# A change to a kernel

A Trainium2 kernel in Tile for eight cores. Each change is traced through the code before it is run; then its result is given, and at the end why.

## The inputs

From the reference program:

~~~python
D_MODEL = 1024
BATCH = 1
SEQ = 1024
DEPTH = 1
D_MIX = D_MODEL
D_SSM = D_MIX // 2
SSM_GROUP = 16
N_SSM_GROUPS = D_SSM // SSM_GROUP
SSM_STATE = 64
N_DIR = 2
D_FOURIER = D_MIX - D_SSM
N_FOURIER_HEADS = 4
FOURIER_HEAD_DIM = D_FOURIER // N_FOURIER_HEADS
D_FF = 2816
CONV_WIDTH = 3
RMS_EPS = 1e-6
DT_MIN = 1e-3
DT_MAX = 1e-1
kernel_name = "hymba_style_s5_fnet_convffn_encoder"
_drawn_inputs = setup_float32
def setup_float32(seed: int = 0) -> dict:
    key = jax.random.key(0)
    ks = jax.random.split(key, 24)
    f32 = jnp.float32
    G, P, H = N_SSM_GROUPS, SSM_STATE, SSM_GROUP
    def nrm(k, shape, scale):
        return jax.random.normal(k, shape, f32) * scale
    x = jax.random.normal(ks[0], (BATCH, SEQ, D_MODEL), f32)
    g_mix = 1.0 + nrm(ks[1], (DEPTH, D_MODEL), 0.02)
    w_in = nrm(ks[2], (DEPTH, D_MODEL, D_MIX), D_MODEL ** -0.5)
    ssm_lam_re = -0.5 * jnp.exp(nrm(ks[3], (DEPTH, N_DIR, G, P), 0.05))
    n_idx = jnp.arange(P, dtype=f32)
    ssm_lam_im = math.pi * n_idx + nrm(ks[4], (DEPTH, N_DIR, G, P), 0.01)
    ssm_log_dt = jax.random.uniform(ks[5], (DEPTH, N_DIR, G), f32,
                                    math.log(DT_MIN), math.log(DT_MAX))
    b_scale = (2.0 * H) ** -0.5
    ssm_b_re = nrm(ks[6], (DEPTH, N_DIR, G, P, H), b_scale)
    ssm_b_im = nrm(ks[7], (DEPTH, N_DIR, G, P, H), b_scale)
    c_scale = P ** -0.5
    ssm_c_re = nrm(ks[8], (DEPTH, N_DIR, G, H, P), c_scale)
    ssm_c_im = nrm(ks[9], (DEPTH, N_DIR, G, H, P), c_scale)
    ssm_d = nrm(ks[10], (DEPTH, D_SSM), 1.0)
    w_glu = nrm(ks[11], (DEPTH, D_SSM, D_SSM), D_SSM ** -0.5)
    b_glu = nrm(ks[12], (DEPTH, D_SSM), 0.02)
    w_fourier = nrm(ks[13], (DEPTH, N_FOURIER_HEADS, FOURIER_HEAD_DIM, FOURIER_HEAD_DIM),
                    FOURIER_HEAD_DIM ** -0.5)
    w_out = nrm(ks[14], (DEPTH, D_MIX, D_MODEL), D_MIX ** -0.5)
    g_ffn = 1.0 + nrm(ks[15], (DEPTH, D_MODEL), 0.02)
    w_up = nrm(ks[16], (DEPTH, D_MODEL, 2 * D_FF), D_MODEL ** -0.5)
    conv_w = nrm(ks[17], (DEPTH, CONV_WIDTH, 2 * D_FF), CONV_WIDTH ** -0.5)
    conv_b = nrm(ks[18], (DEPTH, 2 * D_FF), 0.02)
    w_down = nrm(ks[19], (DEPTH, D_FF, D_MODEL), D_FF ** -0.5)
    g_final = 1.0 + nrm(ks[20], (D_MODEL,), 0.02)
    return {
        "x": x, "g_mix": g_mix, "w_in": w_in,
        "ssm_lam_re": ssm_lam_re, "ssm_lam_im": ssm_lam_im, "ssm_log_dt": ssm_log_dt,
        "ssm_b_re": ssm_b_re, "ssm_b_im": ssm_b_im, "ssm_c_re": ssm_c_re, "ssm_c_im": ssm_c_im,
        "ssm_d": ssm_d, "w_glu": w_glu, "b_glu": b_glu, "w_fourier": w_fourier,
        "w_out": w_out, "g_ffn": g_ffn, "w_up": w_up, "conv_w": conv_w, "conv_b": conv_b,
        "w_down": w_down, "g_final": g_final,
    }
def setup_float32(seed=0):
    import zlib
    import numpy as np
    out = dict(_drawn_inputs(seed))
    spreads = {}
    factors = {'g_mix': 4.707,
     'ssm_lam_re': 8.0,
     'b_glu': 8.0,
     'g_ffn': 4.033,
     'conv_b': 4.046,
     'g_final': 2.95}
    for name, (base, spread) in spreads.items():
        noise = np.random.default_rng([zlib.crc32(name.encode()), seed]).standard_normal(out[name].shape)
        drawn = base * np.exp(spread * noise) if base else spread * noise
        out[name] = __import__('jax').numpy.asarray(drawn.astype(out[name].dtype))
    for name, factor in factors.items():
        out[name] = (out[name] * factor).astype(out[name].dtype)
    return out
def setup_inputs():
    return {k: jnp.asarray(v).astype(jnp.bfloat16) for k, v in setup_float32(0).items()}
~~~

## The kernel

This version passes the check below.

~~~python
import contextlib
import math
import ml_dtypes
import numpy as np
import concourse.bass as bass
from concourse import mybir
from concourse.libnrt import get_dma_mask_from_physical
from concourse.replica_groups import PhysicalAddress, logical_to_physical_core_id
AF = mybir.ActivationFunctionType
ALU = mybir.AluOpType
BF = mybir.dt.bfloat16
F32 = mybir.dt.float32
ALL = ("core_a", "core_b", "hbm")
GROUPS = [list(range(8))]
TWO_PI = 2.0 * math.pi
NFF = 11
UPG = ((0, 2), (2, 4), (4, 6), (6, 8), (8, 11))
NOWN = 5
NEARLY = 2
EPS = 1e-6
STAGES = ((0, 32), (32, 32), (64, 32), (96, 32))
MAGIC = 12582912.0
TURN = 2.0 * math.pi * (1 - 1e-6)
C_ID, C_CC, C_SC, C_IOTA = 0, 128, 256, 384
C_END = 512
NK = 257
def input_shard_spec():
    return {
        "ssm_lam_re": (None, None, ALL, None),
        "ssm_lam_im": (None, None, ALL, None),
        "ssm_log_dt": (None, None, ALL),
        "ssm_b_re": (None, None, ALL, None, None),
        "ssm_b_im": (None, None, ALL, None, None),
        "ssm_c_re": (None, None, ALL, None, None),
        "ssm_c_im": (None, None, ALL, None, None),
        "ssm_d": (None, ALL),
    }
def _constants():
    c = np.zeros((128, C_END), np.float64)
    p = np.arange(128)
    c[:, C_ID : C_ID + 128] = np.eye(128)
    ang = 2 * np.pi * ((p[:, None] * p[None, :]) % 128) / 128
    c[:, C_CC : C_CC + 128] = np.cos(ang) / np.sqrt(128)
    c[:, C_SC : C_SC + 128] = np.sin(ang) / np.sqrt(128)
    c[:, C_IOTA : C_IOTA + 128] = p[None, :]
    tok = 8 * p[:, None] + np.arange(8)[None, :]
    k = np.arange(NK)
    ang = 2 * np.pi * ((tok[:, :, None] * k[None, None, :]) % 1024) / 1024
    cs = np.concatenate([np.cos(ang), np.sin(ang)], 2) / 32
    edge = np.zeros((2, 8, 130))
    edge[0, 1:, 0] = 1
    edge[1, :7, 129] = 1
    b = ml_dtypes.bfloat16
    return [np.ascontiguousarray(v).astype(b) for v in (c, cs, edge)]
def _route(arm, rank):
    base = arm.logical - arm.logical % 8
    dst = logical_to_physical_core_id(base + rank)
    return PhysicalAddress.from_phys(dst), get_dma_mask_from_physical(arm.pa.phys, dst)
def kernel(tc, ins, outs):
    nc = tc.nc
    V, S, G, T = nc.vector, nc.scalar, nc.gpsimd, nc.tensor
    out = outs[0]
    c_np, cs_np, ed_np = _constants()
    cst_d = nc.inline_tensor(c_np, "cst")
    cs_d = nc.inline_tensor(cs_np, "cstab")
    ed_d = nc.inline_tensor(ed_np, "edge")
    pid = nc.sync.partition_id()
    x_d = ins["x"]
    with tc.sbuf_pool(name="wp", bufs=1) as wp, tc.psum_pool(name="ps", bufs=8) as pp:
        def ps(shape, dt=F32):
            return pp.tile(shape, dt, tag="b", name="b")
        sp = wp
        def sb(shape, dt, name, pool=None):
            return (pool or sp).tile(shape, dt, name=name, tag=name)
        wup = [sb([128, 2, 8, 128 * (b - a)], BF, f"wup{a}", wp) for a, b in UPG]
        wout = sb([128, 8, 1024], BF, "wout", wp)
        wglu = sb([128, 4, 512], BF, "wglu", wp)
        cst = sb([128, C_END], BF, "cst_sb", wp)
        gfin = {w: sb([128, 8 * w], BF, f"gfin{w}", wp) for w in (32,)}
        psel = {w: sb([128, w], F32, f"psel{w}", wp) for w in (32,)}
        pall = {w: sb([128, 128 // w, w], BF, f"pall{w}", wp) for w in (32,)}
        vec = sb([128, 96], F32, "vec", wp)
        bgh = sb([128, 4], F32, "bgh", wp)
        xown = sb([128, 1024], BF, "xown", wp)
        xh = sb([128, 1024], BF, "xh", wp)
        hsel = sb([128, 130], BF, "hsel", wp)
        zz = sb([64, 8, 130], BF, "zz", wp)
        yf = sb([64, 8, 130], BF, "yf", wp)
        zP = sb([128, 4, 130], BF, "zP", wp)
        fP = sb([128, 4, 130], BF, "fP", wp)
        hid = sb([128, 128], BF, "hid", wp)
        zg = sb([128, 4, 130], BF, "zg", wp)
        gt = sb([128, 4, 130], BF, "gt", wp)
        ones = sb([128, 128], BF, "ones", wp)
        hT = sb([128, 8, 130], BF, "hT", wp)
        hg = sb([128, 8, 130], BF, "hg", wp)
        hn = sb([128, 8, 130], BF, "hn", wp)
        hp = sb([128, 8, 130], BF, "hp", wp)
        sq = sb([128, 8, 130], BF, "sq", wp)
        mhalf = sb([128, 8], F32, "mhalf", wp)
        dum = sb([128, 2], F32, "dum", wp)
        epst = sb([128, 1], F32, "epst", wp)
        ident = cst[:, C_ID : C_ID + 128]
        with tc.sbuf_pool(name="fp", bufs=1) as fp:
            sp = fp
            ET = mybir.EngineType
            man = tc.manual_schedule(engines={ET.PE, ET.DVE, ET.Activation, ET.Pool, ET.SP})
            man.__enter__()
            pst = sb([128, 128], BF, "pst")
            ld4 = sb([128, 2], BF, "ld4")
            V.memset(ones[:], 1.0)
            V.memset(pst[:], 0.0)
            V.memset(dum[:], 0.0)
            win = sb([128, 8, 512], BF, "win")
            wv = [sb([128, 4, 512], BF, f"wv{h}") for h in range(2)]
            w_in = ins["w_in"][0].rearrange("(k p) c -> p k c", p=128)
            def load_in(e, k, c):
                e.dma_start(out=wv[k // 4][:] if c else win[:, k : k + 4, :], in_=w_in[:, k : k + 4, c : c + 512])
            S.dma_start(
                out=pst[0:4, :].rearrange("g (d p) -> g d p", d=2),
                in_=ins["ssm_lam_re"][0].rearrange("d g p -> g d p"),
            )
            S.dma_start(out=ld4[64:68, :], in_=ins["ssm_log_dt"][0].rearrange("d g -> g d"))
            S.dma_start(
                out=pst[32:36, :].rearrange("g (d p) -> g d p", d=2),
                in_=ins["ssm_lam_im"][0].rearrange("d g p -> g d p"),
            )
            load_in(S, 0, 0)
            S.activation(dum[:, 0:1], dum[:, 1:2], AF.Exp)
            nc.sync.dma_start(out=cst[:], in_=cst_d[:, :])
            wf = sb([128, 4, 128], BF, "wf")
            gmx = sb([128, 8], BF, "gmx")
            pg = sb([8, 128], BF, "pg")
            G.dma_start(out=pg[:], in_=ins["g_mix"][0].rearrange("(k p) -> k p", p=128))
            bst = sb([128, 2, 4, 16], BF, "bst")
            nc.sync.dma_start(out=xown[:], in_=x_d[0, bass.ds(pid * 128, 128), :])
            load_in(nc.sync, 4, 0)
            for ri, nm in enumerate(("ssm_b_re", "ssm_b_im")):
                for d in range(2):
                    nc.sync.dma_start(
                        out=bst[64 * d : 64 * d + 64, ri],
                        in_=ins[nm][0, d].rearrange("g p h -> p g h"),
                    )
            nc.sync.dma_start(out=wf[:], in_=ins["w_fourier"][0].rearrange("g p c -> p g c"))
            load_in(nc.sync, 0, 512)
            cstg = sb([64, 2, 2, 64], BF, "cstg")
            for ri, nm in enumerate(("ssm_c_re", "ssm_c_im")):
                nc.sync.dma_start(
                    out=cstg[:, ri], in_=ins[nm][0].rearrange("d g h p -> (g h) d p")
                )
            dc1 = sb([16, 4], BF, "dc1")
            bbp = sb([128, 2, 4, 240], BF, "bbp")
            V.memset(bbp[:], 0.0)
            rep16 = sb([16, 8, 16], BF, "rep16")
            dcol = sb([128, 4], F32, "dcol")
            G.dma_start(out=dc1[:], in_=ins["ssm_d"][0].rearrange("(g h) -> h g", h=16))
            dk = sb([128, 4, 128], BF, "dk")
            cs = sb([128, 8, 2 * NK], BF, "cs")
            vB = sb([128, 128], BF, "vB")
            half = pid % 2
            cw_rows = ins["conv_w"][0].rearrange("k c -> (k c)")
            cw_rows = cw_rows.rearrange("(q s t p) -> s q t p", s=2, t=11, p=128)
            cb_rows = ins["conv_b"][0].rearrange("(q s t p) -> s q t p", s=2, t=11, p=128)
            bgl = sb([128, 4], BF, "bgl")
            V.memset(xh[:], 0.0)
            V.memset(hsel[:], 0.0)
            small = [
                (bgl[:], ins["b_glu"][0].rearrange("(p m) -> p m", m=4)),
                (hsel[0:2, :].unsqueeze(1), ed_d[:, bass.ds(pid, 1), :]),
                (xh[0:1, :], x_d[0, bass.ds((pid * 128 + 1023) % 1024, 1), :]),
                (xh[1:2, :], x_d[0, bass.ds((pid * 128 + 128) % 1024, 1), :]),
            ]
            small.append((vB[0:66, :], cw_rows[bass.ds(half, 1)].rearrange("s q t p -> (s q) t p")))
            small.append((vB[66:88, :], cb_rows[bass.ds(half, 1)].rearrange("s q t p -> (s q) t p")))
            small.append((vB[88:96, :], ins["g_ffn"][0].rearrange("(t p) -> t p", p=128)))
            def load_small(n):
                for _ in range(n):
                    o, i = small.pop(0)
                    nc.sync.dma_start(out=o, in_=i)
            wu = ins["w_up"][0].rearrange("(k p) (b s c) -> s p b k c", p=128, b=2, s=2)
            wd = ins["w_down"][0].rearrange("(s t p) c -> s t p c", s=2, p=128)
            def load_up(n, q):
                a, b = UPG[n]
                nc.sync.dma_start(
                    out=wup[n][:, q],
                    in_=wu[bass.ds(half, 1), :, q, :, 128 * a : 128 * b].rearrange("s p k c -> (s p) k c"),
                )
            V.memset(zz[:, 0, 0:1], 0.0)
            V.memset(zz[:, 7, 129:130], 0.0)
            V.memset(yf[:, 0, 0:1], 0.0)
            V.memset(yf[:, 7, 129:130], 0.0)
            V.memset(mhalf[:], -0.5)
            V.memset(epst[:], EPS)
            X = [sb([128, 4, 128], BF, f"X{r}") for r in range(2)]
            for ri in range(2):
                V.memset(X[ri][0:64, :, 0:1], 0.0)
                V.memset(X[ri][64:128, :, 127:128], 0.0)
            hpi = sb([128, 1], F32, "hpi")
            V.memset(hpi[:], 0.5 * math.pi)
            CW = [sb([128, 4, 17, 16], BF, f"CW{r}") for r in range(2)]
            for ri in range(2):
                V.memset(CW[ri][0:64, :, 0:8, :], 0.0)
                V.memset(CW[ri][64:128, :, 9:17, :], 0.0)
            NQ = 9
            ss = sb([128, 1], F32, "ss")
            rinv = sb([128, 1], F32, "rinv")
            pq = sb([128, 8, 128], BF, "pq")
            utok = sb([128, 8, 64], BF, "utok")
            sndu = sb([128, 8, 64], BF, "sndu")
            sndv = sb([128, 8, 128], BF, "sndv")
            G.tensor_copy(rep16[:], cst[0:16, C_ID : C_ID + 16].unsqueeze(1).to_broadcast([16, 8, 16]))
            w_ps = ps([128, 128])
            def keep_warm(n):
                for _ in range(n):
                    T.matmul(w_ps[:], ones[:], ones[:], start=True, stop=True)
            keep_warm(27)
            V.tensor_copy(
                pst[64:68, :].rearrange("g (d p) -> g d p", d=2),
                ld4[64:68, :].unsqueeze(2).to_broadcast([4, 2, 64]),
            )
            pps = ps([128, 128], BF)
            T.transpose(pps[:], pst[:], ident)
            keep_warm(8)
            pg_ps = ps([128, 8], BF)
            T.transpose(pg_ps[:], pg[:], cst[0:8, C_ID : C_ID + 8])
            xt_ps = [ps([128, 4, 128], BF) for _ in range(2)]
            for k in range(8):
                T.transpose(xt_ps[k // 4][:, k % 4, :], xown[:, 128 * k : 128 * k + 128], ident)
            prm = sb([128, 3, 4], F32, "prm")
            V.tensor_copy(prm[:], pps[:, 0:96].rearrange("p (k c) -> p k c", k=3)[:, :, 0:4])
            dc_ps = ps([128, 4])
            T.matmul(dc_ps[:], rep16[:].rearrange("a b c -> a (b c)"), dc1[:], start=True, stop=True)
            xT = [sb([128, 4, 128], BF, f"xT{h}") for h in range(2)]
            dt = sb([128, 4], F32, "dt")
            S.activation(dt[:], prm[:, 2, :], AF.Exp)
            lam = prm[:, 0:2, :]
            lsq = sb([128, 2, 4], F32, "lsq")
            V.tensor_mul(lsq[:], lam, lam)
            ab = sb([128, 2, 4], F32, "ab")
            den = sb([128, 4], F32, "den")
            V.tensor_mul(ab[:], lam, dt[:].unsqueeze(1).to_broadcast([128, 2, 4]))
            V.tensor_add(den[:], lsq[:, 0], lsq[:, 1])
            qio = cst[:, C_IOTA : C_IOTA + NQ].unsqueeze(2).to_broadcast([128, NQ, 4])
            aq = sb([128, NQ, 4], F32, "aq")
            V.tensor_scalar_mul(ab[:, 1, :], ab[:, 1, :], 1.0 / TWO_PI)
            V.tensor_mul(aq[:], qio, ab[:, 0, :].unsqueeze(1).to_broadcast([128, NQ, 4]))
            V.tensor_copy(gmx[:], pg_ps[:])
            for h in range(2):
                V.tensor_mul(
                    xT[h][:], xt_ps[h][:], gmx[:, 4 * h : 4 * h + 4].unsqueeze(2).to_broadcast([128, 4, 128])
                )
            sc = sb([128, 2, NQ, 4], F32, "sc")
            S.activation(sq[:].rearrange("p a b -> p (a b)")[:, 0:1024], xown[:], AF.Square, accum_out=ss[:])
            eq = sb([128, NQ, 4], F32, "eq")
            S.activation(eq[:], aq[:], AF.Exp)
            th = sb([128, 2, NQ, 4], F32, "th")
            rd = sb([128, 2, NQ, 4], F32, "rd")
            V.tensor_mul(th[:, 1], qio, ab[:, 1, :].unsqueeze(1).to_broadcast([128, NQ, 4]))
            V.reciprocal(den[:], den[:])
            V.tensor_scalar_add(th[:, 0], th[:, 1], 0.25)
            li = sb([128, 2, 4], F32, "li")
            V.tensor_mul(li[:], lam, den[:].unsqueeze(1).to_broadcast([128, 2, 4]))
            V.tensor_scalar(rd[:], th[:], MAGIC, MAGIC, ALU.add, ALU.subtract)
            V.tensor_sub(th[:], th[:], rd[:])
            S.activation(sc[:], th[:], AF.Sin, scale=TURN)
            rot = sb([128, 2, 4, 128], F32, "rot")
            kk = sb([128, 4, 128], F32, "kk")
            cio = cst[:, C_IOTA : C_IOTA + 128].unsqueeze(1).to_broadcast([128, 4, 128])
            rdec = sb([128, 4, 128], F32, "rdec")
            G.tensor_scalar_mul(hid[:], ident, 0.5)
            G.tensor_copy(rdec[:], eq[:, 8, :].unsqueeze(2).to_broadcast([128, 4, 128]))
            G.memset(rdec[:, :, 0:1], 0.0)
            G.tensor_scalar(rinv[:], ss[:], 1.0 / 1024, EPS, ALU.mult, ALU.add)
            G.tensor_tensor(rinv[:], rinv[:], mhalf[:, 0:1], ALU.pow)
            G.tensor_mul(rot[:, 1], cio, th[:, 1, 8, :].unsqueeze(2).to_broadcast([128, 4, 128]))
            pw = sb([128, 2, NQ, 4], F32, "pw")
            V.tensor_mul(pw[:], sc[:], eq[:].unsqueeze(1).to_broadcast([128, 2, NQ, 4]))
            CO = [sb([128, 4, 8, 16], BF, f"CO{r}") for r in range(2)]
            SQ = [128, 4, NQ, 16]
            m1c = sb([128, 2, 4, 144], BF, "m1c")
            m2c = sb([128, 2, 4, 144], BF, "m2c")
            def bc_c(ri):
                return cc[:, ri].unsqueeze(2).to_broadcast(SQ)
            def bc_q(ri):
                return pw[:, ri].rearrange("p q g -> p g q").unsqueeze(3).to_broadcast(SQ)
            def v9(m):
                return m.rearrange("p g (j h) -> p g j h", h=16)
            nn = sb([128, 2, 4], F32, "nn")
            V.tensor_scalar_add(nn[:, 0], pw[:, 0, 1], -1.0)
            V.tensor_copy(nn[:, 1], pw[:, 1, 1])
            pwb = sb([128, 2, 8, 4], F32, "pwb")
            V.tensor_copy(pwb[0:64], pw[0:64, :, 7::-1, :])
            V.tensor_copy(pwb[64:128], pw[64:128, :, 0:8, :])
            q1 = sb([128, 2, 4], F32, "q1")
            q2 = sb([128, 2, 4], F32, "q2")
            V.tensor_mul(q1[:], nn[:], li[:, 0].unsqueeze(1).to_broadcast([128, 2, 4]))
            V.tensor_mul(q2[:], nn[:], li[:, 1].unsqueeze(1).to_broadcast([128, 2, 4]))
            qq = sb([128, 2, 4], F32, "qq")
            V.tensor_add(qq[:, 0], q1[:, 0], q2[:, 1])
            V.tensor_sub(qq[:, 1], q1[:, 1], q2[:, 0])
            V.tensor_scalar(kk[:], rot[:, 1], MAGIC, MAGIC, ALU.add, ALU.subtract)
            b1 = sb([128, 2, 4, 16], F32, "b1")
            b2 = sb([128, 2, 4, 16], F32, "b2")
            BSH = [128, 2, 4, 16]
            V.tensor_mul(b1[:], bst[:], qq[:, 0].unsqueeze(2).unsqueeze(1).to_broadcast(BSH))
            V.tensor_mul(b2[:], bst[:], qq[:, 1].unsqueeze(2).unsqueeze(1).to_broadcast(BSH))
            bb = sb([128, 2, 4, 16], F32, "bb")
            V.tensor_sub(bb[:, 0], b1[:, 0], b2[:, 1])
            V.tensor_add(bb[:, 1], b1[:, 1], b2[:, 0])
            keep_warm(3)
            u0_ps = ps([128, 512])
            for k in range(8):
                T.matmul(u0_ps[:], xT[k // 4][:, k % 4, :], win[:, k, :], start=k == 0, stop=k == 7)
            ab_ps = [ps([128, 4, 2, 64]) for _ in range(2)]
            AB = sb([128, 4, 2, 2, 64], BF, "AB")
            for n, c in ((0, C_CC), (1, C_SC)):
                T.matmul(
                    ab_ps[n][:].rearrange("p g s c -> p (g s c)"), cst[:, c : c + 128],
                    wf[:].rearrange("p g c -> p (g c)"), start=True, stop=True,
                )
            S.activation(sndu[:].rearrange("t s f -> t (s f)"), u0_ps[:], AF.Identity, scale=rinv[:])
            S.copy(wv[1][0:1, 0, 0:1], sndu[0:1, 0, 0:1])
            load_in(nc.sync, 4, 512)
            nc.sync.dma_start(out=cs[:], in_=cs_d[:, :, :])
            load_small(4)
            nc.sync.dma_start(out=wglu[:], in_=ins["w_glu"][0].rearrange("(p k) c -> p k c", k=4))
            man.__exit__(None, None, None)
            with tc.collective(replica_groups=GROUPS, shared_outs=[utok[:], pq[:]], sems=2) as a2a:
                def exchange(n, dst, src):
                    inc = a2a.remote_dma_broadcast_einops(
                        dst[:], src[:], remote_sem=a2a.sems[n], rearrange="R (P Q) S F -> S (R P) Q F",
                        sizes={"Q": 8},
                    )
                    a2a.wait_inc(a2a.sems[n], inc, acquire=[dst[:]])
                exchange(0, utok, sndu)
                tc.no_sync_barrier()
                man = tc.manual_schedule(engines={ET.PE, ET.DVE, ET.Activation, ET.Pool, ET.SP})
                man.__enter__()
                S.copy(dcol[:], dc_ps[:])
                for n in range(2):
                    S.copy(AB[:, :, :, n, :], ab_ps[n][:])
                keep_warm(6)
                G.tensor_sub(rot[:, 1], rot[:, 1], kk[:])
                S.copy(bbp[:, 0, :, 112:128], bb[:, 0])
                S.mul(bbp[:, 1, :, 112:128], bb[:, 1], -1.0)
                rt = sb([128, 2, 4, 128], BF, "rt")
                S.activation(rt[:, 1], rot[:, 1], AF.Sin, scale=TURN)
                S.activation(rot[:, 0], rot[:, 1], AF.Abs)
                S.activation(rt[:, 0], rot[:, 0], AF.Sin, scale=-TURN, bias=hpi[:])
                BL = [sb([128, 4, 128], BF, f"BL{r}") for r in range(2)]
                m1 = [sb([128, 4, 128], BF, f"m1{r}") for r in range(2)]
                m2 = [sb([128, 4, 128], BF, f"m2{r}") for r in range(2)]
                SH = [128, 4, 8, 16]
                def bc_b(ri):
                    return bb[:, ri].unsqueeze(2).to_broadcast(SH)
                def bc_p(ri):
                    return pwb[:, ri].rearrange("p j g -> p g j").unsqueeze(3).to_broadcast(SH)
                def v4(m):
                    return m[:].rearrange("p g (j h) -> p g j h", h=16)
                G.tensor_mul(v4(m2[1]), bc_b(1), bc_p(0))
                V.tensor_mul(v4(m1[0]), bc_b(0), bc_p(0))
                V.tensor_mul(v4(m2[0]), bc_b(1), bc_p(1))
                V.tensor_sub(BL[0][:], m1[0][:], m2[0][:])
                utg = sb([128, 4, 8, 16], BF, "utg")
                V.tensor_copy(utg[:], utok[:].rearrange("c j (g h) -> c g j h", h=16))
                V.tensor_mul(v4(m1[1]), bc_b(0), bc_p(1))
                V.tensor_add(BL[1][:], m1[1][:], m2[1][:])
                vt_ps = ps([128, 4, 128])
                def project_v(h):
                    for k in range(4):
                        for g in range(4):
                            T.matmul(
                                vt_ps[:, g, :], wv[h][:, k, 128 * g : 128 * g + 128], xT[h][:, k, :],
                                start=h == 0 and k == 0 and g == 0, stop=h == 1 and k == 3, skip_group_check=True,
                            )
                project_v(0)
                c_ps = ps([128, 2, 64], BF)
                for ri in range(2):
                    T.transpose(
                        c_ps[:, ri, :], cstg[:, ri].rearrange("q d p -> q (d p)"), cst[0:64, C_ID : C_ID + 64]
                    )
                cc = sb([128, 2, 4, 16], F32, "cc")
                S.copy(cc[:].rearrange("p r g h -> p r (g h)"), c_ps[:])
                bt_ps = [ps([128, 4, 128], BF) for _ in range(2)]
                BT = [sb([128, 4, 128], BF, f"BT{r}") for r in range(2)]
                u_ps = ps([128, 4, 128], BF)
                U = sb([128, 4, 128], BF, "U")
                for g in range(4):
                    T.transpose(bt_ps[0][:, g, :], BL[0][:, g, :], ident)
                S.copy(BT[0][:], bt_ps[0][:])
                for g in range(4):
                    T.transpose(u_ps[:, g, :], utg[:, g].rearrange("c j h -> c (j h)"), ident)
                keep_warm(9)
                S.copy(U[:], u_ps[:])
                for g in range(4):
                    T.transpose(bt_ps[1][:, g, :], BL[1][:, g, :], ident)
                S.copy(BT[1][:], bt_ps[1][:])
                G.tensor_mul(v9(m2c[:, 0]), bc_c(1), bc_q(1))
                G.tensor_mul(v9(m2c[:, 1]), bc_c(1), bc_q(0))
                G.tensor_mul(
                    dk[:], ident.unsqueeze(1).to_broadcast([128, 4, 128]),
                    dcol[:].unsqueeze(2).to_broadcast([128, 4, 128]),
                )
                V.tensor_mul(v9(m1c[:, 0]), bc_c(0), bc_q(0))
                V.tensor_mul(v9(m1c[:, 1]), bc_c(0), bc_q(1))
                e_ps = [ps([128, 4, 128]) for _ in range(2)]
                E = [sb([128, 4, 128], BF, f"E{r}") for r in range(2)]
                for ri in range(2):
                    for g in range(4):
                        T.matmul(e_ps[ri][0:64, g, :], BT[ri][:, g, 0:64], U[:, g, :], start=True, stop=True)
                        T.matmul(e_ps[ri][64:128, g, :], BT[ri][:, g, 64:128], U[:, g, ::-1], start=True, stop=True)
                    S.copy(E[ri][:], e_ps[ri][:])
                    keep_warm(3 if ri == 0 else 0)
                def taps(e, ri):
                    o = ALU.add if ri else ALU.subtract
                    e.tensor_tensor(CW[ri][0:64, :, 8:17, :], v9(m1c[:, ri])[0:64], v9(m2c[:, ri])[0:64], o)
                    e.tensor_tensor(CW[ri][64:128, :, 8::-1, :], v9(m1c[:, ri])[64:128], v9(m2c[:, ri])[64:128], o)
                def taps_out(e, ri):
                    e(CO[ri][0:64], CW[ri][0:64, :, 9:17, :])
                    e(CO[ri][64:128], CW[ri][64:128, :, 0:8, :])
                taps(G, 1)
                cosT, sinT = rt[:, 0], rt[:, 1]
                t1 = [sb([128, 4, 128], BF, f"t1{i}") for i in range(4)]
                zin = [sb([128, 4, 128], BF, f"zin{r}") for r in range(2)]
                Z = [sb([128, 4, 128], BF, f"Z{r}") for r in range(2)]
                def scan(ri):
                    V.tensor_tensor_scan(
                        Z[ri][:].rearrange("p g c -> p (g c)"),
                        rdec[:].rearrange("p g c -> p (g c)"),
                        zin[ri][:].rearrange("p g c -> p (g c)"),
                        0.0,
                        ALU.mult,
                        ALU.add,
                    )
                taps(V, 0)
                V.tensor_mul(t1[0][:], E[0][:], cosT)
                V.tensor_mul(t1[2][:], E[0][:], sinT)
                V.tensor_mul(t1[1][:], E[1][:], sinT)
                V.tensor_mul(t1[3][:], E[1][:], cosT)
                V.tensor_add(zin[0][:], t1[0][:], t1[1][:])
                V.tensor_sub(zin[1][:], t1[2][:], t1[3][:])
                scan(0)
                project_v(1)
                vT = sb([128, 4, 128], BF, "vT")
                S.copy(CO[0][0:64], CW[0][0:64, :, 9:17, :])
                S.copy(vT[:], vt_ps[:])
                S.copy(CO[0][64:128], CW[0][64:128, :, 0:8, :])
                k_ps = ps([128, 4, 128])
                def kernel(ri, g0, g1):
                    for g in range(g0, g1):
                        for odd in range(2):
                            w = 112 - 16 * odd
                            for i in range(4):
                                a = 7 - 2 * i - odd
                                T.matmul(
                                    k_ps[32 * i : 32 * i + 32, g, :], bbp[:, ri, g, w : w + 32],
                                    CW[ri][:, g, 1 + a : 9 + a, :].rearrange("p q h -> p (q h)"),
                                    start=ri == 0 and g == 0 and odd == 0, stop=False, skip_group_check=True,
                                    tile_position=(0, 32 * i),
                                )
                kernel(0, 0, 2)
                keep_warm(8)
                v_ps = [ps([128, 4, 128]) for _ in range(2)]
                for g in range(4):
                    T.matmul(
                        v_ps[g // 2][:, 2 * (g % 2) : 2 * (g % 2) + 2, :], vT[:, g, :],
                        AB[:, g].rearrange("p s n c -> p (s n c)"), start=g % 2 == 0, stop=g % 2 == 1,
                        skip_group_check=True,
                    )
                for n in range(2):
                    S.activation(sndv[:, 4 * n : 4 * n + 4, :], v_ps[n][:], AF.Identity, scale=rinv[:])
                kernel(0, 2, 4)
                keep_warm(8)
                wo = ins["w_out"][0].rearrange("(h p k) c -> h p k c", h=2, k=4)
                nc.sync.dma_start(out=wout[:, 4:6], in_=wo[1, :, 0:2])
                load_small(len(small))
                S.copy(wout[0:1, 6, 0:1], sndv[0:1, 4, 0:1])
                nc.sync.dma_start(out=wout[:, 6:8], in_=wo[1, :, 2:4])
                S.activation(dum[:, 0:1], rt[:, 0, 0, 0:1], AF.Gelu_apprx_tanh)
                man.__exit__(None, None, None)
                exchange(1, pq, sndv)
            tc.no_sync_barrier()
            man = tc.manual_schedule(engines={ET.PE, ET.DVE, ET.Activation, ET.Pool, ET.SP})
            man.__enter__()
            w1 = [sb([128, 4, 128], BF, f"t1{i}") for i in range(4)]
            G.tensor_mul(w1[0][:], Z[0][:], cosT)
            scan(1)
            def chunk_state(e, ri, d):
                a, b = w1[2 * ri], w1[2 * ri + 1]
                o = ALU.subtract if ri else ALU.add
                if d == 0:
                    e.tensor_tensor(X[ri][0:64, :, 1:128], a[0:64, :, 0:127], b[0:64, :, 0:127], o)
                else:
                    e.tensor_tensor(X[ri][64:128, :, 0:127], a[64:128, :, 126::-1], b[64:128, :, 126::-1], o)
            V.tensor_mul(w1[1][:], Z[1][:], sinT)
            V.tensor_mul(w1[3][:], Z[0][:], sinT)
            chunk_state(G, 0, 1)
            chunk_state(V, 0, 0)
            V.tensor_copy(wout[0:1, 0, 0:1], w1[3][0:1, 0, 0:1])
            nc.sync.dma_start(out=wout[:, 0:2], in_=wo[0, :, 0:2])
            nc.sync.dma_start(out=wout[:, 2], in_=wo[0, :, 2])
            V.tensor_mul(w1[2][:], Z[1][:], cosT)
            chunk_state(V, 1, 0)
            chunk_state(V, 1, 1)
            kernel(1, 0, 4)
            for g in range(4):
                T.matmul(k_ps[:, g, :], ident, dk[:, g, :], start=False, stop=True, skip_group_check=True)
            KM = sb([128, 4, 128], BF, "KM")
            S.copy(KM[:], k_ps[:])
            S.copy(CO[1][0:64], CW[1][0:64, :, 9:17, :])
            keep_warm(8)
            quarter = [ps([128, NK]) for _ in range(2)]
            for odd in range(2):
                for j in range(odd, 8, 2):
                    for n in range(2):
                        T.matmul(
                            quarter[odd][64 * n : 64 * n + 64], pq[:, j, 64 * n : 64 * n + 64],
                            cs[:, j, NK * n : NK * n + NK], start=j == odd, stop=j == odd + 6,
                        )
            fsd = sb([128, 2, NK], BF, "fsd")
            fod = sb([128, NK], BF, "fod")
            S.copy(fod[:], quarter[1][:])
            S.copy(CO[1][64:128], CW[1][64:128, :, 0:8, :])
            V.tensor_add(fsd[:, 0, :], quarter[0][:], fod[:])
            V.tensor_sub(fsd[:, 1, :], quarter[0][:], fod[:])
            y_ps = ps([128, 4, 128])
            for g in range(4):
                T.matmul(
                    y_ps[:, g, :], U[:, g, :], KM[:, g, :], start=g == 0, stop=False, skip_group_check=True
                )
            for ri in range(2):
                for g in range(4):
                    T.matmul(
                        y_ps[:, g, :], X[ri][:, g, :], CO[ri][:, g].rearrange("p j h -> p (j h)"),
                        start=False, stop=ri == 1, skip_group_check=True,
                    )
            Zt = hn[:].rearrange("p a b -> p (a b)")[:, 0:512].rearrange("p (j g h) -> p j g h", j=8, g=4)
            S.activation(
                Zt.rearrange("c j g h -> c g j h"),
                y_ps[:].rearrange("c g (j h) -> c g j h", h=16),
                AF.Gelu_apprx_tanh,
            )
            fy = yf[:].rearrange("p (h b r) i -> p h b r i", h=2, b=2)
            V.tensor_sub(
                fy[:, :, 0, :, 1:129], fsd[0:64, :, 0:256].rearrange("p h (r i) -> p h r i", i=128),
                fsd[64:128, :, 0:256].rearrange("p h (r i) -> p h r i", i=128),
            )
            V.tensor_add(
                fy[:, ::-1, 1, :, 1:129], fsd[0:64, :, 256:0:-1].rearrange("p h (r i) -> p h r i", i=128),
                fsd[64:128, :, 256:0:-1].rearrange("p h (r i) -> p h r i", i=128),
            )
            V.tensor_copy(yf[:, 1:8, 0:1], yf[:, 0:7, 128:129])
            V.tensor_copy(yf[:, 0:7, 129:130], yf[:, 1:8, 1:2])
            z_ps = [ps([64, 4, 128]) for _ in range(2)]
            for j in (0, 7, 1, 2, 3, 4, 5, 6):
                T.matmul(
                    z_ps[j // 4][:, j % 4, :], Zt[:, j].rearrange("c g h -> c (g h)"), hid[:], start=True, stop=True
                )
            zo = zz[:, :, 1:129].rearrange("p r (c j) -> p r c j", j=8)
            S.copy(zz[:, 1:8, 0:1], z_ps[1][:, 3, 15:127:16].unsqueeze(2))
            V.tensor_copy(zo[:, :, :, 0:4], z_ps[0][:].rearrange("p j (r c) -> p r c j", c=16))
            S.copy(zo[:, :, :, 4:8], z_ps[1][:].rearrange("p j (r c) -> p r c j", c=16))
            V.tensor_copy(zz[:, 0:7, 129:130], z_ps[0][:, 0, 16:128:16].unsqueeze(2))
            S.mul(bgh[:], bgl[:], 0.5)
            V.tensor_copy(wout[0:1, 3, 0:1], zz[0:1, 0, 1:2])
            nc.sync.dma_start(out=wout[:, 3], in_=wo[0, :, 3])
            for n in range(3):
                for q in range(2):
                    load_up(n, q)
            man.__exit__(None, None, None)
            tc.no_sync_barrier()
            vps = ps([128, 96], BF)
            T.transpose(vps[:], vB[0:96, :], cst[0:96, C_ID : C_ID + 96])
            V.tensor_copy(vec[:], vps[:])
            with tc.collective(replica_groups=GROUPS, shared_outs=[fP[:], zP[:]], sems=2) as cc:
                for n, (dst, src) in enumerate(((fP, yf), (zP, zz))):
                    inc = cc.remote_dma_broadcast_einops(
                        dst[:], src[:], remote_sem=cc.sems[n], rearrange="R (P Q) S F -> S (R P) Q F",
                        sizes={"Q": 4},
                    )
                    cc.wait_inc(cc.sems[n], inc.ins.remote_sem_inc() if hasattr(inc, "ins") else inc, acquire=[dst[:]])
        with tc.sbuf_pool(name="lp", bufs=1, reuse_waits="tile") as lp:
            wdn = []
            def load_dn(t):
                nc.sync.dma_start(out=wdn[t][:], in_=wd[bass.ds(half, 1), t].rearrange("s p c -> (s p) c"))
            for t in range(NFF):
                wdn.append(sb([128, 1024], BF, f"wdn{t}", lp))
            gal = [sb([128, 8, 8 * w], BF, f"gal{t}", lp) for t, w in STAGES]
            for w in (32,):
                G.tensor_add(psel[w][:], cst[:, C_ID : C_ID + w], cst[:, C_ID + w : C_ID + 2 * w])
                for c in range(2, 128 // w):
                    G.tensor_add(psel[w][:], psel[w][:], cst[:, C_ID + c * w : C_ID + (c + 1) * w])
                G.tensor_copy(pall[w][:], psel[w][:].unsqueeze(1).to_broadcast([128, 128 // w, w]))
            man = tc.manual_schedule(engines={ET.PE, ET.Activation, ET.DVE})
            man.__enter__()
            hb = [ps([128, 3, 130]) for _ in range(3)]
            def hps(m):
                return hb[m // 3][:, m % 3, :]
            for m in range(8):
                T.matmul(
                    hps(m), xh[:, 128 * m : 128 * m + 128], hsel[:], start=m % 3 == 0, stop=False,
                    skip_group_check=True,
                )
                T.matmul(
                    hps(m)[:, 1:129], xown[:, 128 * m : 128 * m + 128], ident, start=False, stop=False,
                    skip_group_check=True,
                )
            w2_ps = ps([128, 512])
            def keep_warm2(n):
                for _ in range(n):
                    T.matmul(w2_ps[:, 0:128], ones[:], ones[:], start=True, stop=True)
            def up_mm(o, i, b, src):
                n = next(n for n, g in enumerate(UPG) if i < g[1])
                w = 128 * (i - UPG[n][0])
                for k in range(8):
                    T.matmul(o, wup[n][:, b, k, w : w + 128], src[:, k, :], start=k == 0, stop=k == 7)
            keep_warm2(4)
            for k in range(4):
                for m in range(8):
                    T.matmul(
                        hps(m), wout[:, 4 + k, 128 * m : 128 * m + 128], fP[:, k, :], start=False, stop=False,
                        skip_group_check=True,
                    )
            for m in range(4):
                g_ps = ps([128, 130])
                for k in range(4):
                    T.matmul(g_ps[:], wglu[:, k, m:512:4], zP[:, k, :], start=k == 0, stop=k == 3)
                S.activation(gt[:, m, :], g_ps[:], AF.Tanh, bias=bgh[:, m : m + 1], scale=1.0)
                V.scalar_tensor_tensor(zg[:, m], gt[:, m], 1.0, zP[:, m], ALU.add, ALU.mult)
            S.activation(dum[:, 0:1], gt[:, 3, 0:1], AF.Sqrt, scale=0.0)
            s_ps = ps([128, 130])
            def sums(b):
                for m in range(3 * b, min(3 * b + 3, 8)):
                    T.matmul(s_ps[:], ones[:], sq[:, m, :], start=m == 0, stop=m == 7)
            for b in range(3):
                m0, m1 = 3 * b, min(3 * b + 3, 8)
                for k in range(4):
                    for m in range(m0, m1):
                        T.matmul(
                            hps(m), wout[:, k, 128 * m : 128 * m + 128], zg[:, k, :], start=False, stop=k == 3,
                            skip_group_check=True,
                        )
                S.activation(sq[:, m0:m1, :], hb[b][:, 0 : m1 - m0, :], AF.Square)
                V.tensor_mul(
                    hg[:, m0:m1, :], hb[b][:, 0 : m1 - m0, :],
                    vec[:, 88 + m0 : 88 + m1].unsqueeze(2).to_broadcast([128, m1 - m0, 130]),
                )
            for b in range(3):
                sums(b)
            early = []
            for i in range(NEARLY):
                u_p = ps([128, 2, 130])
                for b in range(2):
                    up_mm(u_p[:, b, :], i, b, hg)
                early.append(u_p)
            rbf = sb([128, 130], F32, "rbf", wp)
            rbs = sb([128, 130], BF, "rbs", wp)
            S.activation(rbf[:], s_ps[:], AF.Sqrt, bias=epst[:], scale=1.0 / 1024)
            with nc.allow_low_precision("row scales enter the normalised tokens in bf16"):
                V.reciprocal(rbs[:], rbf[:])
            S.activation(dum[:, 0:1], rbf[:, 0:1], AF.Gelu_apprx_tanh)
            for q in range(4):
                V.tensor_mul(
                    hn[:, 2 * q : 2 * q + 2, :], hg[:, 2 * q : 2 * q + 2, :],
                    rbs[:].unsqueeze(1).to_broadcast([128, 2, 130]),
                )
            V.tensor_copy(wdn[0][0:1, 0:1], hn[0:1, 7, 0:1])
            for b in range(3):
                m0, m1 = 3 * b, min(3 * b + 3, 8)
                S.copy(hT[:, m0:m1, :], hb[b][:, 0 : m1 - m0, :])
            man.__exit__(None, None, None)
            dn = iter(range(NFF))
            for n in range(3, len(UPG)):
                for _ in range((3, 1)[n - 3]):
                    load_dn(next(dn))
                for q in range(2):
                    load_up(n, q)
            for t in dn:
                load_dn(t)
            def to_peer(cc, dst, src):
                for arm in tc.SwitchCoreId([mybir.EngineType.Pool], n=128):
                    pa, mask = _route(arm, (arm.logical % 8) ^ 1)
                    cc.remote_dma(
                        dst, src, remote_sem=cc.sems[0], pid=pa.pnc, routing_id=pa.rid, dma_engine_mask=mask
                    )
                cc.wait_inc(cc.sems[0], 16, acquire=[dst])
            with tc.collective(
                replica_groups=GROUPS, shared_outs=[hp[:]], sems=1, alternate_barrier_sems=True
            ) as cc:
                to_peer(cc, hp[:], hn[:])
            man = tc.manual_schedule(engines={ET.PE})
            man.__enter__()
            op = lp
            quart = [ps([128, 256])]
            o_ps = [ps([128, 512]) for _ in range(2)]
            def grp(k, c, a=0, b=None):
                w = STAGES[k][1]
                return quart[k][w * c : w * c + w, a : b or 8 * w]
            def residual(k):
                t, w = STAGES[k]
                for j in range(w // 16):
                    for c in range(128 // w):
                        T.matmul(
                            grp(k, c, 128 * j, 128 * j + 128), hT[:, c * (w // 16) + j, 1 + t : 1 + t + w], ident,
                            start=j == 0, stop=False, skip_group_check=True, tile_position=(0, w * c),
                        )
            def add_peer(k):
                t, w = STAGES[k]
                for c in range(128 // w):
                    T.matmul(
                        grp(k, c), ident[:, t : t + w], ps_in[:, 8 * w * c : 8 * w * c + 8 * w],
                        start=False, stop=False, skip_group_check=True, tile_position=(0, w * c),
                    )
            def down_own(k, a, b):
                t, w = STAGES[k]
                for i in range(a, b):
                    for c in range(128 // w):
                        T.matmul(
                            grp(k, c), ho[i][:, t : t + w], wdn[i][:, 8 * w * c : 8 * w * c + 8 * w],
                            start=False, stop=i == NFF - 1, skip_group_check=True, tile_position=(0, w * c),
                        )
            ps_out = sb([128, 1024], BF, "ps_out", lp)
            ps_in = sb([128, 1024], BF, "ps_in", lp)
            def up(i, src, own, defer=False):
                us = []
                for b in range(2):
                    if own and i < NEARLY:
                        u = op.tile([128, 130], F32, tag="us", name="us", bufs=4)
                        V.tensor_mul(u[:], early[i][:, b, :], rbs[:])
                    else:
                        u = ps([128, 130])
                        up_mm(u[:], i, b, src)
                    us.append(u)
                cv = [op.tile([128, 128], F32, tag=f"cv{b}", name=f"cv{b}", bufs=3) for b in range(2)]
                ga = op.tile([128, 128], F32, tag="ga", name="ga", bufs=3)
                if own:
                    hh = op.tile([128, 128], BF, name=f"ho{i}")
                else:
                    hh = op.tile([128, 128], BF, tag="hh", name="hh", bufs=5)
                for b in range(2):
                    t = i + 11 * b
                    S.activation(
                        cv[b][:], us[b][:, 1:129], AF.Identity,
                        bias=vec[:, 66 + t : 67 + t], scale=vec[:, 22 + t : 23 + t],
                    )
                for c, o in ((0, 0), (2, 44)):
                    for b in range(2):
                        t = i + 11 * b + o
                        V.scalar_tensor_tensor(
                            cv[b][:], us[b][:, c : c + 128], vec[:, t : t + 1], cv[b][:], ALU.mult, ALU.add
                        )
                def fin():
                    S.activation(ga[:], cv[0][:], AF.Gelu_apprx_tanh)
                    (G if i < NOWN or NOWN + 1 < i < NFF - 1 and own else V).tensor_mul(hh[:], ga[:], cv[1][:])
                if defer:
                    return hh, fin
                fin()
                return hh
            def down(hh, i, o, a, b, first=False, last=False):
                T.matmul(o[:], hh[:], wdn[i][:, a:b], start=first, stop=last, skip_group_check=True)
            ho, hq = {}, {}
            def down_peer(i):
                for h in range(2):
                    down(hq[i], i, o_ps[h], 512 * h, 512 * h + 512, i == 0, i == NFF - 1)
            for i in range(NOWN):
                ho[i] = up(i, hn, True)
            for w in (32,):
                G.tensor_copy(gfin[w][0:1, 0:1], ho[NOWN - 1][0:1, 0:1])
                for c in range(128 // w):
                    nc.sync.dma_start(
                        out=gfin[w][w * c : w * c + w, :],
                        in_=ins["g_final"][8 * w * c : 8 * w * c + 8 * w].rearrange("(o d) -> o d", o=1).to_broadcast([w, 8 * w]),
                    )
            for i in range(NFF):
                hq[i] = up(i, hp, False)
                if i == 2:
                    residual(0)
                    down_own(0, 0, 3)
                if i >= 4:
                    down_peer(i - 4)
            for i in range(3):
                ho[NOWN + i] = up(NOWN + i, hn, True)
                for j in ((NFF - 4, NFF - 3), (NFF - 2,), (NFF - 1,))[i]:
                    down_peer(j)
            S.copy(ps_out[:, 0:512], o_ps[0][:])
            V.tensor_copy(ps_out[:, 512:1024], o_ps[1][:])
            man.__exit__(None, None, None)
            with tc.collective(
                replica_groups=GROUPS, shared_outs=[ps_in[:]], sems=1, alternate_barrier_sems=True
            ) as cc:
                to_peer(cc, ps_in[:], ps_out[:])
            with tc.collective(
                replica_groups=GROUPS, shared_outs=[g[:, 1:8, :] for g in gal], sems=len(STAGES), alternate_barrier_sems=True
            ) as cc:
                man = tc.manual_schedule(engines={ET.PE, ET.Activation, ET.DVE})
                man.__enter__()
                fin = None
                for i in range(NOWN + 3, NFF):
                    ho[i], nxt = up(i, hn, True, defer=True)
                    if fin:
                        fin()
                    fin = nxt
                fin()
                S.activation(dum[:, 0:1], ho[NFF - 1][:, 0:1], AF.Sqrt, scale=0.0)
                fs = op.tile([128, 4], BF, name="fs")
                ms = op.tile([128, 4], F32, name="ms")
                fr = op.tile([128, 4], F32, name="fr")
                jf = op.tile([128, 512], BF, name="jf")
                og = [op.tile([128, 8 * w], BF, name=f"og{t}") for t, w in STAGES]
                tot = {}
                def squares(k):
                    w = STAGES[k][1]
                    with nc.allow_low_precision("partial sums of squares in bf16"):
                        S.activation(
                            jf[:, 0 : 8 * w], quart[k][:], AF.Square, scale=1.0 / 32, accum_out=fs[:, k : k + 1]
                        )
                    V.tensor_mul(og[k][:], quart[k][:], gfin[w][:])
                def norm(k):
                    tot[k] = ps([128, 1])
                    T.matmul(
                        tot[k][:], pall[STAGES[k][1]][:].rearrange("p c t -> p (c t)"), fs[:, k : k + 1],
                        start=True, stop=True,
                    )
                    S.activation(ms[:, k : k + 1], tot[k][:], AF.Sqrt, bias=epst[:])
                    V.reciprocal(fr[:, k : k + 1], ms[:, k : k + 1])
                    V.tensor_scalar_mul(gal[k][:, 0, :], og[k][:], fr[:, k : k + 1])
                add_peer(0)
                down_own(0, 3, NFF - 1)
                for k in range(4):
                    if k < 3:
                        quart.append(ps([128, 256]))
                        residual(k + 1)
                        add_peer(k + 1)
                    if k == 0:
                        down_own(1, 0, 4)
                    down_own(k, NFF - 1, NFF)
                    squares(k)
                    if k < 3:
                        down_own(k + 1, 4 if k == 0 else 0, NFF - 1)
                    norm(k)
                man.__exit__(None, None, None)
                for arm in tc.SwitchCoreId([ET.Pool, ET.SP], n=128):
                    r = arm.logical % 8
                    if r:
                        pa, mask = _route(arm, 0)
                        for k in range(4):
                            cc.remote_dma(
                                gal[k][:, r, :], gal[k][:, 0, :], remote_sem=cc.sems[k], pid=pa.pnc,
                                routing_id=pa.rid, dma_engine_mask=mask,
                            )
                    else:
                        cc.wait_entry_barrier(synchronizes=[g[:, 1:8, :] for g in gal])
                        n = 0
                        for q in range(1, 8):
                            src = logical_to_physical_core_id(arm.logical + q)
                            n += bin(get_dma_mask_from_physical(src, arm.pa.phys)).count("1")
                        for k, (t, w) in enumerate(STAGES):
                            cc.wait_inc(cc.sems[k], n, acquire=[gal[k][:, 1:8, :]])
                            rows = out[0].rearrange("(q t) d -> t q d", q=8)[t : t + w]
                            for c in range(128 // w):
                                nc.sync.dma_start(
                                    out=rows[:, :, 8 * w * c : 8 * w * c + 8 * w],
                                    in_=gal[k][w * c : w * c + w, :, :],
                                )
~~~

## The check

Each version is built for the chip and then run in the instruction-level simulator with its race detector on. The run must end, and the outputs must be finite and agree with the reference within bounds. A version can fail by a data race, a semaphore race, a deadlock, NaN or inf, wrong values, a read of memory that it has not written, or a refusal by the build. The simulator fills memory that was never written with NaN and refuses most reads of bytes that still belong to an earlier tile. Tile gives a tile its slot at its first write; tiles of one tag take their slots in the order in which the code first writes them, while other ready work may be reordered; a deadlock over slots is found when the kernel is built.

## Change 1, to the kernel above

~~~diff
--- before.py
+++ after.py
@@ -507,10 +507,9 @@
                 T.matmul(k_ps[:, g, :], ident, dk[:, g, :], start=False, stop=True, skip_group_check=True)
             KM = sb([128, 4, 128], BF, "KM")
             S.copy(KM[:], k_ps[:])
-            S.copy(CO[1][0:64], CW[1][0:64, :, 9:17, :])
             keep_warm(8)
             quarter = [ps([128, NK]) for _ in range(2)]
-            for odd in range(2):
+            for odd in (1, 0):
                 for j in range(odd, 8, 2):
                     for n in range(2):
                         T.matmul(
@@ -520,6 +519,7 @@
             fsd = sb([128, 2, NK], BF, "fsd")
             fod = sb([128, NK], BF, "fod")
             S.copy(fod[:], quarter[1][:])
+            S.copy(CO[1][0:64], CW[1][0:64, :, 9:17, :])
             S.copy(CO[1][64:128], CW[1][64:128, :, 0:8, :])
             V.tensor_add(fsd[:, 0, :], quarter[0][:], fod[:])
             V.tensor_sub(fsd[:, 1, :], quarter[0][:], fod[:])
@@ -551,6 +551,8 @@
             )
             V.tensor_copy(yf[:, 1:8, 0:1], yf[:, 0:7, 128:129])
             V.tensor_copy(yf[:, 0:7, 129:130], yf[:, 1:8, 1:2])
+            V.tensor_copy(wout[0:1, 3, 0:1], yf[0:1, 1, 0:1])
+            nc.sync.dma_start(out=wout[:, 3], in_=wo[0, :, 3])
             z_ps = [ps([64, 4, 128]) for _ in range(2)]
             for j in (0, 7, 1, 2, 3, 4, 5, 6):
                 T.matmul(
@@ -562,8 +564,7 @@
             S.copy(zo[:, :, :, 4:8], z_ps[1][:].rearrange("p j (r c) -> p r c j", c=16))
             V.tensor_copy(zz[:, 0:7, 129:130], z_ps[0][:, 0, 16:128:16].unsqueeze(2))
             S.mul(bgh[:], bgl[:], 0.5)
-            V.tensor_copy(wout[0:1, 3, 0:1], zz[0:1, 0, 1:2])
-            nc.sync.dma_start(out=wout[:, 3], in_=wo[0, :, 3])
+            V.tensor_copy(wup[0][0:1, 0, 0, 0:1], zz[0:1, 0, 1:2])
             for n in range(3):
                 for q in range(2):
                     load_up(n, q)
@@ -615,18 +616,21 @@
                 for k in range(8):
                     T.matmul(o, wup[n][:, b, k, w : w + 128], src[:, k, :], start=k == 0, stop=k == 7)
             keep_warm2(4)
-            for k in range(4):
+            def out_f(k):
                 for m in range(8):
                     T.matmul(
                         hps(m), wout[:, 4 + k, 128 * m : 128 * m + 128], fP[:, k, :], start=False, stop=False,
                         skip_group_check=True,
                     )
+            for k in range(3):
+                out_f(k)
             for m in range(4):
                 g_ps = ps([128, 130])
                 for k in range(4):
                     T.matmul(g_ps[:], wglu[:, k, m:512:4], zP[:, k, :], start=k == 0, stop=k == 3)
                 S.activation(gt[:, m, :], g_ps[:], AF.Tanh, bias=bgh[:, m : m + 1], scale=1.0)
                 V.scalar_tensor_tensor(zg[:, m], gt[:, m], 1.0, zP[:, m], ALU.add, ALU.mult)
+            out_f(3)
             S.activation(dum[:, 0:1], gt[:, 3, 0:1], AF.Sqrt, scale=0.0)
             s_ps = ps([128, 130])
             def sums(b):
~~~

### Trace

1. The hunks, in order.
 - `S.copy(CO[1][0:64], ...)` moves from after the `KM` copy to after the `fod` copy, on the ScalarE queue.
 - The `quarter` loop runs `for odd in (1, 0)`: PSUM tag "b", two tiles [128,257] F32.
 - A touch of `wout[0:1, 3, 0:1]` now reads `yf[0:1, 1, 0:1]`, and the DMA into `wout[:, 3]` comes before `z_ps`.
 - The old touch of `wout` from `zz` becomes a touch of `wup[0][0:1, 0, 0, 0:1]` ahead of the `load_up` calls.
 - `out_f(k)` wraps the Fourier output matmuls; k = 0..2 stay before the GLU loop and k = 3 comes after it.

2. Who reads `CO[1]`? The `y_ps` loop with ri = 1 reads `CO[1][:, g]`, traced later than both copies. The sources `CW[1][0:64, :, 9:17, :]` come from `taps(G, 1)` and the early memsets, long before. Tile derives the ScalarE-to-TensorE wait from the access. Could a manual queue order make a cycle? ScalarE now runs KM, fod, CO[1] low, CO[1] high. `fod` needs `quarter[1]`, which needs `pq` and `cs`; neither needs `CO[1]`. No cycle.

3. Quarter loop. For odd = 1, j = 1, 3, 5, 7: start at j == 1, stop at j == odd + 6 = 7. For odd = 0, j = 0, 2, 4, 6: start at 0, stop at 6. Within each j, n = 0 writes partitions 0..63 and n = 1 writes 64..127; the zero region is per bank and quadrant, so each half starts its own bits. Flags remain right.

4. First writes now put `quarter[1]` before `quarter[0]`. Both have tag "b" with eight slots. Does the slot rotation deadlock? A tile takes its slot when first written, and TensorE's order is the code's. Tiles near here are `w_ps`, `k_ps`, `quarter[1]`, `quarter[0]`, `y_ps`, then `z_ps` pair. The older ones, `e_ps`, `v_ps`, `vt_ps`, are read by ScalarE or VectorE instructions traced before the quarters: E copies, `sndv` activations, `vT`. `k_ps` is released by the KM copy, ahead of `fod`. Swapping two adjacent first writers makes each wait only on earlier readers. `quarter[1]` is read by `fod`, `quarter[0]` by the two VectorE ops; `z_ps` and `vps` follow. It closes.

5. `V.tensor_add(fsd[:, 0, :], quarter[0][:], fod[:])` has one PSUM input, unchanged. It waits on both quarter[0] and fod, so the swap merely lets ScalarE copy while odd = 0 accumulates in another bank.

6. New touch: who writes `yf[0:1, 1, 0:1]`? `V.tensor_copy(yf[:, 1:8, 0:1], yf[:, 0:7, 128:129])` writes rows 1..7 column 0, two lines above. Its source `yf[:, 0, 128]` is from `fy` with columns 1:129. Defined. The touch is SBUF BF to SBUF BF, partition 0, legal on VectorE.

7. Does the DMA overwrite the touch in order? Both write `wout[0,3,0]`; Tile tracks write-after-write, so the SP DMA waits for VectorE. `wout[:, 3]` has no reader until the zg matmuls with k = 3. `wo` is still in scope, and index `wo[0, :, 3]` gives [128, 1024]. The DMA waits on the yf chain, which does not depend on SP work issued later.

8. The wup touch: `wup[0]` is [128, 2, 8, 256] BF; index `[0:1, 0, 0, 0:1]` has four dims, result [1,1], matching `zz[0:1, 0, 1:2]`. Is `zz[0,0,1]` written? `zo[:, :, :, 0:4]` covers row 0, column 1 (c = 0, j = 0). Then `load_up(0, 0)` writes `wup[0][:, 0]`, the touched element included, so the final value is the weight. `load_up(0, 1)` has no touch but queues behind on SP. No earlier write of `wup` is lost, as the loads are its only other writers and all come after the touch.

9. Does moving the SP waits affect the exchange? `load_up` still waits for zz through the touch, and remote sends issue after `man.__exit__`; the wait needs nothing from the `fP` and `zP` exchange.

10. `out_f(3)`: it reads `wout[:, 7]` and `fP[:, 3]` with start and stop False, into the three `hb` banks. Bits were set by the xh/xown matmuls, whose start flags are on m = 0, 3, 6. `g_ps` takes its own banks: `hb` 3, `w2_ps` 1, `g_ps` rotates over the remaining four, with `vps` copied out earlier. `g_ps` readers are Tanh activations that need only zP, wglu and bgh. Sums commute; stop=k == 3 comes later in the zg loop. All four k are covered once each.

11. Closure name: `out_f` uses `hps`, `wout`, `fP`, all bound; its parameter k is local. The zg matmuls follow on TensorE in order, and `sq` reads `hb[b]` after that group.

12. Weighing: every moved instruction keeps its producers ahead and each sum keeps its terms. The riskiest new access is the `wup[0]` touch, closed by `load_up(0, 0)` overwriting it under a tracked dependency. A remaining small risk is slot or queue ordering under manual scheduling, where no cycle was found. The forecast is a pass.

Verdict before the run: it passes the check (chance of passing: 92 in 100).

### Result

The version passed the check.

## Why change 1 passed

A near version was refused by the build:

~~~text
AssertionError: tensor_tensor: in0 and in1 cannot both be in PSUM; an instruction reads at most one non-scalar input from PSUM (copy one to SBUF first)
~~~

From that version to this one:

~~~diff
--- before.py
+++ after.py
@@ -508,8 +508,7 @@
             KM = sb([128, 4, 128], BF, "KM")
             S.copy(KM[:], k_ps[:])
-            S.copy(CO[1][0:64], CW[1][0:64, :, 9:17, :])
             keep_warm(8)
             quarter = [ps([128, NK]) for _ in range(2)]
-            for odd in range(2):
+            for odd in (1, 0):
                 for j in range(odd, 8, 2):
                     for n in range(2):
@@ -519,7 +518,10 @@
                         )
             fsd = sb([128, 2, NK], BF, "fsd")
-            V.tensor_add(fsd[:, 0, :], quarter[0][:], quarter[1][:])
-            V.tensor_sub(fsd[:, 1, :], quarter[0][:], quarter[1][:])
+            fod = sb([128, NK], BF, "fod")
+            S.copy(fod[:], quarter[1][:])
+            S.copy(CO[1][0:64], CW[1][0:64, :, 9:17, :])
             S.copy(CO[1][64:128], CW[1][64:128, :, 0:8, :])
+            V.tensor_add(fsd[:, 0, :], quarter[0][:], fod[:])
+            V.tensor_sub(fsd[:, 1, :], quarter[0][:], fod[:])
             y_ps = ps([128, 4, 128])
             for g in range(4):
~~~

The place where the change could most easily have broken is the combine of the two `quarter` accumulators, which sit in two PSUM tiles. VectorE may take one tensor input from PSUM, as the PSUM page states and as the near version's message repeats: "in0 and in1 cannot both be in PSUM". That version wrote `V.tensor_add(fsd[:, 0, :], quarter[0][:], quarter[1][:])` and was refused. Here `S.copy(fod[:], quarter[1][:])` puts one operand in SBUF, so both VectorE operations read `quarter[0]` and `fod`. The kernel before the change has the same copy. The change only makes it cheaper to wait for: `for odd in (1, 0)` finishes `quarter[1]` first, so the copy can run while the other bank accumulates. `start=j == odd` and `stop=j == odd + 6` hold in either order.

The other edits keep their producers ahead. `yf[0:1, 1, 0:1]` is written by `V.tensor_copy(yf[:, 1:8, 0:1], yf[:, 0:7, 128:129])` before the touch reads it. The touched element of `wup[0]` is overwritten by `load_up(0, 0)`. `out_f(3)` adds the same fourth term before the zg matmuls that carry `stop=k == 3`.

On a chip. No chip run of this version is shown, and a pass in the simulator leaves that open.

The trace in hindsight. The forecast was right. Step 5 decided it: "has one PSUM input, unchanged" is the very condition that the near version broke; step 3 closes the flags.

Step 4 lists "`w_ps`, `k_ps`, `quarter[1]`, `quarter[0]`, `y_ps`, then `z_ps` pair": after the `KM` copy come `keep_warm(8)` matmuls into `w_ps`, first written long before `k_ps`; the list leaves out the `v_ps` pair, first written between `k_ps` and `quarter[1]`, and its conclusion stands.

Step 10 says "`g_ps` rotates over the remaining four"; `hb` takes 3 and `w2_ps` 1 of 8, which leaves 4, and this holds.

Step 2 is false in "and the early memsets": on partitions 0..63 those memsets write indices 0..7 of the third dimension of `CW[1]`, so the source `CW[1][0:64, :, 9:17, :]` comes from `taps(G, 1)` alone; its conclusion stands, since `taps(G, 1)` is traced earlier. The result settles the doubt in step 12 over slot or queue cycles under the manual schedule.

To carry over. When a change reorders or combines PSUM accumulators, check that each VectorE instruction reads at most one tensor from PSUM and that the start and stop flags still hold in the new loop order.
